# A change to a kernel

A Trainium2 kernel in raw Bass. Each change is traced through the code before it is run; then its result is given, and at the end why.

## The inputs

From the reference program:

~~~python
D_MODEL = 2048
BATCH = 1
SEQ = 512
DEPTH = 1
DEC_BATCH = 1
DEC_SEQ = 64
PAST_LEN = 512
CHUNK = 64
HEAD_DIM = 128
D_A = D_MODEL // 2
N_BLOCKS_A = D_A // HEAD_DIM
H_B = D_MODEL // 4 // HEAD_DIM
H_C = D_MODEL // 4 // HEAD_DIM
D_B = H_B * HEAD_DIM
D_C = H_C * HEAD_DIM
D_MIX = D_A + D_B + D_C
CONV_W = 4
LRU_C = 8.0
N_PREV_CHUNKS = 8
BAND = N_PREV_CHUNKS * CHUNK
REL_CLIP = 256
N_REL = 2 * REL_CLIP + 1
D_FF = 4 * D_MODEL
D_IN = 2 * D_A + 3 * D_B + 3 * D_C + H_C
SPLITS = (D_A, 2 * D_A, 2 * D_A + D_B, 2 * D_A + 2 * D_B, 2 * D_A + 3 * D_B,
          2 * D_A + 3 * D_B + D_C, 2 * D_A + 3 * D_B + 2 * D_C, 2 * D_A + 3 * D_B + 3 * D_C)
ALPHA = (2 * DEPTH) ** 0.25
BETA = (8 * DEPTH) ** -0.25
Q_BLOCK = 128
SCALE = HEAD_DIM ** -0.5
LN_EPS = 1e-5
NEG = -1e30
kernel_name = "hybrid_streaming_encoder_step"
~~~

## The kernel

This version passes the check below. Parts that the changes do not touch are left out, as marked.

~~~python
import concourse.bass as bass
from concourse import mybir
from contextlib import ExitStack
F32, F32R = mybir.dt.float32, mybir.dt.float32r
ALU, ACT, AX = mybir.AluOpType, mybir.ActivationFunctionType, mybir.AxisListType
D, SEQ, DEC, PAST, HD, DA, DFF = 2048, 512, 64, 512, 128, 1024, 8192
TOK, HALF = SEQ + DEC, (SEQ + DEC) // 2
KT = D // 128
NA = DA // 128
NH = 4
CONV = 4
NREL, CLIP = 513, 256
# ... lines 13 to 17 left out
UK, UC = 8, 256
N_IB, N_I = 10, 20
IN_A = ((0, 0), (0, 1), (1, 0), (1, 1)) + tuple((j, g) for g in range(2, 8) for j in range(2)) + ((0, 8), (0, 9), (1, 8), (1, 9))
I_SNAP, I_C00, I_SIG, I_POST, I_COMBO, I_F = N_IB, N_IB, 3 * N_IB, 5 * N_IB, 4, 5
# ... lines 22 to 28 left out
N_SUPER, N_BLOCK = 3, 4
U_SUPER = 7 * N_BLOCK
N_O2, N_1A, N_1B, N_S = 2 * G_O2, 2 * G_1A, 2 * G_1B, 2 * G_S
N_F = N_S + N_SUPER * U_SUPER
N_E = N_F + 5 + 4 * N_BLOCK
# ... lines 34 to 39 left out
LOADS_F = LOADS_S + 3 * N_SUPER
POSTS_F = 6 * (N_ALL - N_BLOCK) + 6
C_O1 = 0
C_O2 = C_O1 + 8
SHIFT = (8, -8)
P_BANK = (6, 7, 4, 5, 6)
# ... lines 46 to 53 stand in the diff
CW = 580
S_AT = SEQ + CONV - 1
S_LEN = [128, 256, 384, SEQ, PAST + DEC]
S_OFF = [0, 128, 384, 768, 1280]
S_ALL = sum(S_LEN)
BW = 640
REV = BW - 1 - CLIP
# ... lines 61 to 68 stand in the diff
            return ctx.enter_context(nc.sbuf_tensor(name, shape, dt))
        def sem(name):
            return ctx.enter_context(nc.semaphore(name))
        class Region:
            def __init__(self):
                self.stack = ExitStack()
            def sb(self, name, shape, dt=F32):
                return self.stack.enter_context(nc.sbuf_tensor(name, shape, dt))
# ... lines 77 to 81 left out
        ident = sb("ident", [128, 128])
        ones = sb("ones", [128, 128])
# ... lines 84 to 87 left out
        last = sb("last", [128, 64])
        sb("behind_last", [64, 128])
        eps = sb("eps", [128, 1])
# ... lines 91 to 95 left out
        RST = sb("row_rstd", [128, 6])
# ... lines 97 to 102 left out
        M = r.sb("band_bias", [128, NH, BW])
        r.close()
        r = Region()
        BF = r.sb("fox_bias", [128, S_ALL])
# ... lines 107 to 112 left out
        CQ = [r.sb(f"c_tile{q}", [128, 2, HALF]) for q in range(2)]
# ... lines 114 to 116 left out
        ST = r.sb("row_stats", [128, 6, 8, 6])
# ... lines 118 to 120 left out
        A10_0, A11_0, A10_1F, SIG2F = (r.sb(n, [128, UK, UC]) for n in ("a10_even", "a11_even", "a10_odd_last", "sigma_last"))
        r.close()
        r = Region()
        E4 = r.sb("x1_e4", [128, KT, TOK], F32R)
# ... lines 125 to 131 stand in the diff
        r.close()
        R = sb("resid", [128, KT, TOK])
        r = Region()
        YH = r.sb("y_hi", [128, KT, TOK], F32R)
# ... lines 136 to 144 left out
        HE6, HB01, HE1 = (r.sb(f"h_{n}", [128, UK, HALF]) for n in ("e6", "b01", "e1"))
        r.close()
        r = Region()
        GR, BR, GQ = r.sb("ln2_g_rows", [128, D]), r.sb("ln2_b_rows", [128, D]), r.sb("ln2_g_quarters", [128, QC4])
# ... lines 149 to 151 left out
        S = r.sb("scores", [128, S_ALL])
# ... lines 153 to 167 left out
        YL = r.sb("y_lo", [128, KT, TOK], F32R)
# ... lines 169 to 172 left out
        r.close()
        r = Region()
        r.sb("x1_e7_hi_too", [128, UK * HALF])
# ... lines 176 to 182 stand in the diff
        r.close()
        r = Region()
        r.sb("h_e7_hi", [128, UK, HALF])
# ... lines 186 to 189 left out
        RAWX = [r.sb(f"raw_extra{s}", [128, UK, UC]) for s in range(2)]
# ... lines 191 to 231 left out
        Y1 = r.sb("y_1", [128, KT, HALF])
        r.close()
        sb("region_h", [128, KT * TOK])
        SSA = sb("ss_a", [128, TOK])
        FRAW = sb("w_forget", [128, KT, NH])
        LZ = sb("lz", [128, 4, NA])
        SUM8 = sb("sum_parts", [2 * NH + 1, NH])
# ... lines 239 to 245 stand in the diff
        A00, S10, S11 = RAW[0], [A10_0, A10_1], [A11_0, RAW[1]]
        HE4, HB10_E = R[:, UK:KT, 0:HALF], R[:, UK:KT, HALF:TOK]
        X1 = dict(b00=R[:, 0:UK, 0:HALF], b01=R[:, 0:UK, HALF:TOK], b10=R[:, UK:KT, 0:HALF], b11=R[:, UK:KT, HALF:TOK])
        HSD = nc.dram_tensor("h_scratch", [N_SB, 128, UK, HALF], F32).ap()
        VS = nc.dram_tensor("v_scratch", [N_ALL, 128, 2, HALF], F32).ap()
        YD = nc.dram_tensor("down_scratch", [2, 128, KT, HALF], F32).ap()
# ... lines 252 to 259 left out
        unit_done = sem("unit_done")
# ... lines 261 to 264 left out
        wf_in, wf_zero, wf_hi, wf_lo = sem("w_forget_in"), sem("w_forget_tail"), sem("w_forget_hi"), sem("w_forget_lo")
# ... lines 266 to 275 left out
        a_done, ti_done, th_done, gi_done = sem("a_done"), sem("ti_done"), sem("th_done"), sem("gi_done")
        xc_done, gp_done, gg_done = sem("first_tap_done"), sem("gelu_poly_done"), sem("gelu_gg_done")
        m2_done, sq_done = sem("m2_done"), sem("sq_done")
        y_done, ss_done = sem("y_done"), sem("ss_done")
# ... lines 280 to 285 left out
        ysq, yss, y_mm, y_sd, y_g = (sem(n) for n in ("ysq", "yss", "y_mm", "y_sd", "y_g"))
# ... lines 287 to 291 left out
        ln_sum, ln_mean, ln_xc, ln_sq, ln_ss, ln_var, ln_sd, ln_rs, ln_scaled, x1_done = (
            sem(f"ln1_{n}") for n in ("sum", "mean", "centred", "squared", "sumsq", "variance", "sd", "rstd", "scaled", "done"))
        xs_out, combo = sem("x1_out"), sem("x1_combination")
        f_hi, f_lo = sem("x1_hi"), sem("x1_lo")
# ... lines 296 to 303 left out
        y0_in = [sem(f"down_rest_in{b}") for b in range(4)]
        part_in = [sem(f"part_in{p}") for p in range(4)]
        vd_out, cd_out = ([sem(f"down_{n}{q}") for q in range(2)] for n in ("v_out", "c_out"))
        d_m0, d_ev = sem("down_first_tile"), [sem(f"down_added{m}") for m in range(2)]
        gb_in, rows_t, rows_c = sem("gain_shift_in"), sem("rows_t"), sem("rows_c")
        stats_done, row_sd, row_rs = sem("stats_done"), sem("row_sd"), sem("row_rstd")
        row_g, row_y, rs_diag = (sem(n) for n in ("row_gain", "row_y", "rstd_diagonal"))
# ... lines 311 to 319 stand in the diff
                self.eng, self.s, self.n, self.base, self.stack = eng, s, 0, 0, []
            def __call__(self, ins):
                ins.then_inc(self.s, 1)
                self.n += 1
                self.eng.wait_ge(self.s, self.base + self.n)
            def enter(self, i, per, times):
                self.stack.append((self.n, self.base, per, times))
# ... lines 327 to 455 left out
        def block_f(b):
            return N_SB + N_BLOCK * N_SUPER + b, N_F + 5 + 4 * b, POSTS_F + 5 * b
        def raw_e(v):
            return RAW[v % 2], raw_in[v % 2], 16 * (LOADS_F + 2 + v // 2 + 1)
        def tile_e(v):
            return 4 * P_E[v][1] + 2 * P_E[v][0]
# ... lines 462 to 468 stand in the diff
            return vd_out[b % 2], 16 * (5 * su + 3 + b // 2)
        def c_free(i, su, b):
            return cd_out[i], 16 * (7 * su + 3 + b)
        block = ctx.enter_context(nc.Block())
        @block.sync
        def _(sp):
# ... lines 475 to 496 left out
            sp.wait_ge(combo, 4)
            sp.wait_ge(f_lo, 4)
# ... lines 499 to 784 left out
            sp.dma_start(HB10_F[:, :, :], h_factor(1, 0, su)).then_inc(part_in[3], 16)
            sp.wait_ge(unit_done, n + 2 + 3)
            sp.wait_ge(lo_done, N_E + 3)
            weights_e(2)
            load_y0(1)
            for v in range(3, 7):
                sp.wait_ge(lo_done, N_E + v - 2 + 3)
# ... lines 792 to 810 stand in the diff
        def _(act):
            chain = Chain(act, act_c)
            load_piece(act, 0, 0)
            def hi_in(u, src):
                act.wait_ge(unit_done, u + 1)
                act.activation(WH[u % 2][:, :, :], src[:, :, :], ACT.Copy).then_inc(hi_done, 1)
# ... lines 817 to 819 left out
            def factor_hi_in(F, src, n):
                act.wait_ge(combo, n)
                act.activation(F[0][:, :, :], src, ACT.Copy).then_inc(f_hi, 1)
            def snapshot_in(a):
# ... lines 824 to 829 left out
                act.activation(VV[q][:, :, :], PS[:, b:b + 2, 0:HALF], ACT.Copy).then_inc(snap, 1)
                act.wait_ge(snap, g + 1)
                act.dma_start(VIN[g], VV[q][:, :, :]).then_inc(va_out[q], 16)
            def store_c00(g):
                act.wait_ge(c00_add, g + 1)
                act.dma_start(in_rows(0, g, 0), CQ[g % 2][:, :, :]).then_inc(ca_out[g % 2], 16)
# ... lines 836 to 845 left out
            for a in range(4, N_I):
# ... lines 847 to 856 left out
                if a == 5:
                    act.wait_ge(vec_t, 1)
                    act.activation(VT1[:, :], PS[:, 6, 0:96], ACT.Copy).then_inc(vec_done, 1)
# ... lines 860 to 1068 left out
            def deviation_c(h):
                act.wait_ge(y_mm, 2 + h)
                act.activation(QR[:, HALF * h:HALF * h + HALF], PS[:, 6 + h, 0:HALF], ACT.Sqrt, bias=eps[:, :],
                               scale=1.0 / (NH * HD)).then_inc(y_sd, 1)
# ... lines 1073 to 1087 left out
            def squares(p, h):
# ... lines 1089 to 1100 left out
            def hi_1a(a):
                buf, landed, count = raw_1a(a)
# ... lines 1103 to 1194 left out
            def hi_a(su, a):
                buf, landed, count = raw_a(su, a)
# ... lines 1197 to 1244 left out
            def first_products(su):
                A = phase_a(su)
                g, _ = sb_down(su, 0)
                for a in range(8):
# ... lines 1249 to 1261 left out
                    act.activation(tile[:, :, :], PS[:, b:b + 2, 0:HALF], ACT.Copy).then_inc(snap, 1)
                    for n, (F, raw) in enumerate(((F7, HE7[:, :, :]), (F6, HE6[:, :, :]), (F5, HE1[:, :, :]), (F4, HE4))):
                        if a == n:
                            act.wait_ge(combo, I_COMBO + 4 * su + 5 + n)
# ... lines 1266 to 1273 left out
            for a in range(5):
# ... lines 1275 to 1283 left out
                act.activation(tile[:, :, :], PS[:, b:b + 2, 0:HALF], ACT.Copy).then_inc(snap, 1)
                if a < 3:
                    act.wait_ge(combo, I_COMBO + 4 * su + 5 + a)
                    factor_hi((F7, F6, F5)[a], (HE7, HE6, HE1)[a][:, :, :])
            def hi_e(v):
                buf, landed, count = raw_e(v)
                act.wait_ge(landed, count)
                act.wait_ge(unit_done, N_E + v + 1)
                act.activation(WH[(v + 1) % 2][:, :, :], buf[:, :, :], ACT.Copy).then_inc(hi_done, 1)
            for b in range(N_BLOCK):
# ... lines 1294 to 1300 left out
                else:
                    hi_e(0)
                    hi_e(1)
                    act.wait_ge(combo, I_COMBO + 4 * su + 8)
                    factor_hi(F4F, HE1[:, :, :])
            def rows_copy(s):
# ... lines 1307 to 1316 stand in the diff
            def row_centred(h, t, n):
                act.wait_ge(row_rs, n)
                r = row_tile(h, t)
# ... lines 1320 to 1350 stand in the diff
            for s, n in ((lo_done, 2), (hi_done, 1), (unit_done, 2), (ev[0], 1), (ev[1], 1), (pv_done, 2), (yv, 1), (bf_done, 1),
                         (va_out[0], 16), (va_out[1], 16), (ca_out[0], 16), (ca_out[1], 16), (c_out[0], 16), (c_out[1], 16),
                         (v_out[1], 16), (d_ev[0], 1), (d_ev[1], 1), (raw_in[0], 32), (raw_in[1], 32)):
                dve.sem_inc(s, n)
            chain(dve.memset(eps[:, :], EPS))
            def lo_in(u, src):
                dve.wait_ge(hi_done, u + 2)
                dve.tensor_tensor(WL[u % 2][:, :, :], src[:, :, :], WH[u % 2][:, :, :].bitcast(F32), ALU.subtract).then_inc(lo_done, 1)
            def first_quarter_in(a):
# ... lines 1360 to 1364 left out
                dve.tensor_tensor(CQ[q][:, :, :], PS[:, b:b + 2, 0:HALF], VV[q][:, :, :], ALU.add).then_inc(c00_add, 1)
            def factor_lo_in(F, src, n):
                dve.wait_ge(f_hi, n)
                dve.tensor_tensor(F[1][:, :, :], src, F[0][:, :, :].bitcast(F32), ALU.subtract).then_inc(f_lo, 1)
            def combine_in(out, a, b, n, minus=False):
                if minus:
                    dve.scalar_tensor_tensor(out, a, -1.0, b, ALU.mult, ALU.subtract).then_inc(combo, 1)
                else:
                    dve.tensor_tensor(out, a, b, ALU.subtract).then_inc(combo, 1)
                dve.wait_ge(combo, n)
# ... lines 1375 to 1579 left out
            def head(hc):
                q, h, par = hc // NH, hc % NH, hc % 2
                def score(i):
                    n = DEC if i == 4 else 128
                    dve.wait_ge(sc, hc * 5 + (i + 1))
                    if q:
                        dve.wait_ge(bf_done, 5 * h + i + 2)
                        bias = BF[0:n, S_OFF[i]:S_OFF[i] + S_LEN[i]]
                    else:
                        at = 0 if i == 4 else 512 - 128 * i
                        bias = one(M, h)[0:n, at:at + S_LEN[i]]
# ... lines 1591 to 1676 left out
            def add_out(v, m):
                h, u = divmod(v, 8)
                dve.wait_ge(*((unit_done, N_O2 + v + 3) if m else (o_m0, v + 1)))
                at = R[:, 2 * u + m, HALF * h:HALF * h + HALF]
# ... lines 1681 to 1683 left out
            def wide(ap):
                return ap.unsqueeze(1).to_broadcast([128, 4, HALF])
# ... lines 1686 to 1843 left out
            def factor_rest(F, raw, n):
                dve.wait_ge(f_hi, I_F + n)
                dve.tensor_tensor(F[1][:, :, :], raw[:, :, :], F[0][:, :, :].bitcast(F32), ALU.subtract).then_inc(f_lo, 1)
# ... lines 1847 to 1987 left out
            def lo_e(v):
                buf, _, _ = raw_e(v)
                dve.wait_ge(hi_done, N_E + v + 2)
                dve.tensor_tensor(WL[(v + 1) % 2][:, :, :], buf[:, :, :], WH[(v + 1) % 2][:, :, :].bitcast(F32), ALU.subtract).then_inc(lo_done, 1)
            for b in range(N_BLOCK):
# ... lines 1993 to 2006 left out
                dve.tensor_tensor(CQ[0][:, :, :], PS[:, 2:4, 0:HALF], VV[q][:, :, :], ALU.add).then_inc(post, 1)
# ... lines 2008 to 2016 left out
                dve.scalar_tensor_tensor(CQ[1][:, :, :], PS[:, 4:6, 0:HALF], -1.0, CQ[0][:, :, :], ALU.mult, ALU.subtract).then_inc(post, 1)
                dve.scalar_tensor_tensor(VV[q][:, :, :], PS[:, 4:6, 0:HALF], -1.0, VV[q][:, :, :], ALU.mult, ALU.subtract).then_inc(post, 1)
# ... lines 2019 to 2021 left out
                else:
                    dve.wait_ge(part_in[0], 16 * (su + 3))
                    dve.wait_ge(post, I_POST + p + 3)
                    dve.tensor_tensor(Y1[:, 14:16, :], Y1[:, 14:16, :], CQ[1][:, :, :], ALU.add).then_inc(y1_added, 1)
                    lo_e(0)
                dve.wait_ge(unit_done, n + 3 + 3)
                dve.tensor_tensor(CQ[0][:, :, :], PS[:, 6:8, 0:HALF], CQ[0][:, :, :], ALU.add).then_inc(post, 1)
                if not final:
                    lo_1b(n + 5, 0, S10F[q])
                else:
                    dve.wait_ge(post, I_POST + p + 5)
                    dve.tensor_tensor(Y1[:, 12:14, :], Y1[:, 12:14, :], CQ[0][:, :, :], ALU.add).then_inc(y1_added, 1)
# ... lines 2034 to 2040 stand in the diff
                for t in range(2):
                    st = dve.bn_stats(out=ST[:, 3 * h + t, u, :], in_=row_tile(h, t)[:, UC * u:UC * u + UC])
# ... lines 2043 to 2049 stand in the diff
                chain(mv)
                chain(dve.bn_aggr(out=MV[0:32, 3 * h + 2, :], in_=ST[0:32, 3 * h + 2, :, :]))
                for q in range(1, 4):
                    dve.tensor_copy(MV[32 * q:32 * q + 32, 3 * h + 2, :], MV[0:32, 3 * h + 2, :])
                for t in range(2):
                    mv = dve.bn_aggr(out=MV[:, 3 * h + t, :], in_=ST[:, 3 * h + t, :, :])
                mv.then_inc(stats_done, 1)
                dve.wait_ge(stats_done, STATS + n)
            def gain(h, t, c):
                r = row_tile(h, t)[:, c]
                dve.scalar_tensor_tensor(r, r, MV[:, 3 * h + t, 0:1], (GQ if t == 2 else GR)[:, c], ALU.subtract, ALU.mult).then_inc(row_g, 1)
            def shift(n, h, t, c):
                r = row_tile(h, t)[:, c]
                dve.wait_ge(row_g, n)
                dve.scalar_tensor_tensor(r, r, RST[:, 3 * h + t:3 * h + t + 1], (BQ if t == 2 else BR)[:, c], ALU.mult, ALU.add).then_inc(row_y, 1)
            def row_rstd(n, h):
                dve.wait_ge(row_sd, ROW_SD + n)
                dve.reciprocal(RST[:, 3 * h:3 * h + 3], RST[:, 3 * h:3 * h + 3]).then_inc(row_rs, 1)
# ... lines 2068 to 2118 stand in the diff
            chain(pool.memset(ident[:, :], 0.0))
            pool.affine_select(out=ident[:, :], in_=ident[:, :], compare_op=ALU.not_equal, fill=1.0, base=0,
                               pattern=[[-1, 128]], channel_multiplier=1).then_inc(const_done, 1)
            pool.memset(ones[:, :], 1.0).then_inc(const_done, 1)
            pool.memset(FW[:, 2 * NH * KT:].bitcast(F32), 0.0).then_inc(wf_zero, 1)
# ... lines 2124 to 2136 left out
            for dst, at, src in rows:
                v = src.rearrange("a (t p) -> (a t) p", p=128)
                pool.dma_start(dst[at:at + v.shape[0], :], v).then_inc(vec_in, 16)
            pool.dma_start(LF[:, 4:8, :], fox_logf.rearrange("(j p) h -> p j h", p=128)).then_inc(vec_in, 16)
            pool.dma_start(SUM8[2 * NH:2 * NH + 1, :], b_forget).then_inc(vec_in, 16)
# ... lines 2142 to 2159 left out
            def gelu_arg(i):
                pool.wait_ge(gp_done, i + 1)
                settle(pool)
                pool.tensor_tensor(AA[:, 0:TOK], AA[:, 0:TOK], GT[:, :], ALU.mult).then_inc(gi_done, 1)
# ... lines 2164 to 2195 left out
            for h in range(NH):
                pool.wait_ge(fb_in, 16 * (h + 1))
                for i in range(5):
                    n = DEC if i == 4 else 128
                    src = flat(FB)[0:n, SEQ:SEQ + PAST + DEC] if i == 4 else flat(FB)[:, 0:S_LEN[i]]
                    at = BF[0:n, S_OFF[i]:S_OFF[i] + S_LEN[i]]
# ... lines 2202 to 2207 left out
            for k in range(KT):
                pool.wait_ge(o_ev[k % 2], k // 2 + 1)
                if k == 0:
                    pool.tensor_copy(NS[:, :], R[:, 0, 0:HALF]).then_inc(ln_sum, 1)
                else:
                    pool.tensor_tensor(NS[:, :], NS[:, :], R[:, k, 0:HALF], ALU.add).then_inc(ln_sum, 1)
                pool.wait_ge(ln_sum, k + 1)
            pool.wait_ge(snap, I_SNAP + 4)
            for h in range(2):
                c = slice(HALF * h, HALF * h + HALF)
                for p in range(4):
                    pool.wait_ge(x1_done, KT * h + 4 * p + 4)
# ... lines 2220 to 2227 left out
            for su in range(N_SUPER):
# ... lines 2229 to 2240 left out
                for b in range(N_BLOCK):
                    g, _ = sb_down(su, b)
                    for count, i, l, tile, out in ((9, 1, 1, CQ[1], cd_out[1]), (11, 0, 1, CQ[0], cd_out[0]), (12, 1, 0, VV[b % 2], vd_out[b % 2])):
                        pool.wait_ge(post, I_POST + 6 * g + count)
                        add_rows(b, i, l, tile, out)
            for a, (j, b) in enumerate(P_F):
                pool.wait_ge(snap, I_SNAP + 2 * N_SB + 8 * N_SUPER + a + 1)
# ... lines 2248 to 2250 left out
                else:
                    pool.wait_ge(*((cd_out[0], 16 * (7 * N_SUPER + 2)) if b else (vd_out[0], 16 * (5 * N_SUPER + 2))))
                add_rows(b, 0, 0, tile, out)
            for b in range(N_BLOCK):
                _, _, p = block_f(b)
                for count, i, l, tile, out in ((3, 1, 1, CQ[1], cd_out[1]), (4, 1, 0, VV[b % 2], vd_out[b % 2]), (5, 0, 1, CQ[0], cd_out[0])):
                    if b < N_BLOCK - 1 or l == 0:
# ... lines 2258 to 2279 stand in the diff
            for _ in range(12):
                pe.transpose(PS[:, 3, 0:128], ident[:, :], ident[:, :])
            def block_product(s, m, k, F, bank, first, final, again=False):
                a, b = WH[s][:, k, 128 * m:128 * m + 128], WL[s][:, k, 128 * m:128 * m + 128]
                for n, (w, x) in enumerate(((a, F[0]), (a, F[1]), (b, F[0]))):
# ... lines 2285 to 2291 left out
            def z_products(n):
# ... lines 2293 to 2295 left out
                else:
                    pe.wait_ge(f_lo, 3)
                for p in range(2):
                    for k in range(KT):
                        F = ((F1, F2), (F7, F3))[n][k // UK]
# ... lines 2301 to 2477 left out
            def lower(v, m, ks):
# ... lines 2479 to 2596 left out
            def first_products(su):
                for a, (j, b) in enumerate(P_A):
                    pe.wait_ge(lo_done, su * U_SUPER + (N_S + a + 3))
                    if a < 2:
                        pe.wait_ge(f_lo, I_F + su * 7 + (8 + a))
# ... lines 2602 to 2612 left out
            for a, (j, b) in enumerate(P_F):
                pe.wait_ge(lo_done, N_F + a + 3)
                if a < 2:
                    pe.wait_ge(f_lo, I_F + su * 7 + 9)
# ... lines 2617 to 2622 left out
            for b in range(N_BLOCK):
                g, n, p = block_f(b)
                for j, (F, bank, before) in enumerate(((F6, 0, 1), (F5, 2, 2), (F7, 4, 4), (F3, 6, 5))):
                    pe.wait_ge(lo_done, n + j + 3)
                    if b == 0:
                        pe.wait_ge(f_lo, I_F + su * 7 + (11, 12, 13, 13)[j])
# ... lines 2629 to 2637 left out
            def rows_transposed(s):
                h, u = STEPS[s]
                b = 4 + 2 * (s % 2)
                if s < 2:
                    for i in range(3):
                        pe.wait_ge(part_in[i], 16 * (su + (4, 3, 3)[i]))
# ... lines 2644 to 2660 stand in the diff
                pe.wait_ge(lo_done, N_E + v + 3)
                if v == 3:
                    pe.wait_ge(f_lo, I_F + su * 7 + 14)
                for m in range(2):
                    if v < 2:
                        pe.wait_ge(post, I_POST + p + (2 if m else 1))
                    else:
# ... lines 2668 to 2699 stand in the diff
    import concourse.bacc as _bacc
    from concourse.bass_utils import run_bass_kernel_spmd as _run
    nc = _bacc.Bacc("TRN2", target_bir_lowering=False, num_devices=1)
    tokens = _np.concatenate([inputs["x_prompt"].reshape(SEQ, D), inputs["x_sample"].reshape(DEC, D)])
    laid_out = {"x": tokens.reshape(TOK, KT, 128).transpose(2, 1, 0)}
# ... lines 2705 to 2710 stand in the diff
        rows, columns = w.shape[-2] // (128 * UK), w.shape[-1] // UC
        laid_out[name] = w.reshape(rows, UK, 128, columns, UC).transpose(0, 3, 2, 1, 4)
    arrays, args = {}, []
    for name in _INS:
        a = _np.ascontiguousarray(laid_out[name] if name in laid_out else inputs[name]).reshape(_IN_SHAPES[name])
        arrays[f"in_{name}"] = a
        args.append(nc.dram_tensor(f"in_{name}", a.shape, F32, kind="ExternalInput").ap())
    for name, shape in _OUT_SHAPES.items():
# ... lines 2719 to 2721 left out
    rows = out["out_projected"].reshape(2 * NA + 6 * NH, 128, TOK).transpose(2, 0, 1)
    lru = out["out_lru"].reshape(128, 2, NA).transpose(1, 2, 0)
    def part(r, t, n):
# ... lines 2725 to 2730 stand in the diff
~~~

## The check

Each version is built for the chip and then run in the instruction-level simulator with its race detector on. The run must end, and the outputs must be finite and agree with the reference within bounds. A version can fail by a data race, a semaphore race, a deadlock, NaN or inf, wrong values, a read of memory that it has not written, or a refusal by the build. The simulator fills memory that was never written with NaN and refuses most reads of bytes that still belong to an earlier tile.

## Change 1, to the kernel above

~~~diff
--- before.py
+++ after.py
@@ -46,8 +46,11 @@
 BLK = UK * HALF
 ROW_T = ((0, 128), (128, 128), (256, 32))
 QC4 = D // 4
-STEPS = [(1, u) for u in range(8)] + [(0, u) for u in (2, 4, 6, 0, 1, 3, 5, 7)]
-AFTER = (((0,), (1,)), ((2,), (3, 4)), ((5,), (6,)), ((7,), (8,)), ((9,), (10,)), ((11,), (12,)), ((13,), (14,)))
+STEPS = [(1, u) for u in range(8)]
+AFTER = (((0, 1), (2, 3)), ((4, 5), (6, 7)))
+EARLY = ((4, 6), (8, 10))
+OUT_ORDER = (0, 2, 12, 4, 6, 14, 8, 10)
+N_EARLY = 4 * 128
 P_F = ((0, 0), (0, 1), (0, 2), (0, 3), (1, 0))
 P_E = ((0, 1), (0, 2), (0, 3), (1, 0), (1, 1), (1, 2), (1, 3))
 XW = 584
@@ -61,8 +64,8 @@
 EW = 768
 def encoder_step(nc, x, state_conv, state_lru, band_k, band_v, fox_k, fox_v, fox_logf,
                  w_in, w_f, w_conv, b_conv, w_ra, b_ra, w_rx, b_rx, lam, rel_bias, b_forget, g_mix, w_out,
-                 ln1_g, ln1_b, w_up, w_down, ln2_g, ln2_b,
-                 y_prompt, y_sample, IN, lru, p_fl, s_fl):
+                 ln1_g, ln1_b, w_up, w_down, ln2_g, ln2_b, ln2_columns,
+                 y_first, y_rest, IN, lru, p_fl, s_fl):
     ctx = ExitStack()
     with ctx:
         def sb(name, shape, dt=F32):
@@ -125,7 +128,8 @@
         r.close()
         r = Region()
         ROWS_1 = r.sb("y_rows_1", [128, 2, D])
-        ROWQ = [r.sb(f"y_rows_rest_{h}", [128, QC4]) for h in range(2)]
+        ROWQ = r.sb("y_rows_rest", [128, QC4])
+        r.sb("y_rows_gap_too", [128, QC4])
         BQ = r.sb("ln2_b_quarters", [128, QC4])
         r.sb("y_rows_gap", [128, QC4])
         HB10_F = r.sb("h_b10_last", [128, UK, HALF])
@@ -176,7 +180,7 @@
         X1A = [r.sb(f"x1_alpha{n}", [128, 4, HALF]) for n in range(2)]
         r.close()
         r = Region()
-        Y0, ROWS_0 = r.sb("y_0", [128, KT, HALF]), r.sb("y_rows_0", [128, 2, D])
+        Y0, SQ0 = r.sb("y_0", [128, KT, HALF]), r.sb("y_0_squared", [128, KT, HALF])
         r.close()
         r = Region()
         F7, F3 = ([r.sb(f"x1_{n}_{p}", [128, UK, HALF], F32R) for p in ("hi", "lo")] for n in ("e7", "b11"))
@@ -239,7 +243,10 @@
         gelu0, half = sb("gelu_0", [128, 1]), sb("half", [128, 1])
         PS = ctx.enter_context(nc.psum_tensor("psum", [128, 8, 512], F32))
         PSF = PS[:, :, :].rearrange("p b c -> p (b c)")
-        DIAG = [HB10_F[:, k, 0:128] for k in range(2)]
+        DIAG = HB10_F[:, 1, 0:128]
+        SD0, RS0, DSQ, VAR0, NDELTA = (HB10_F[:, k, :] for k in range(2, 7))
+        SUM0, DSUM = CQ
+        G2, B2 = last[:, 16:32], last[:, 32:48]
         F4 = [E4[:, UK:KT, HALF:TOK], E4[:, UK:KT, 0:HALF]]
         QB, QC, QT, QR = YF[:, KT - 1, :], QF[0], KF[0], VF[0]
         S10F, F4F = [A10_0, A10_1F], F5
@@ -311,9 +318,13 @@
         out_rows, out_rows_p = sem("out_rows"), sem("out_rows_first")
         x1_in, ya_out, ysq_a, ya_in, s4_in = y0_in, row_sd, rs_diag, (y1_added, stats_done), xs_out
         row_z = snap
+        l2_sum, l2_mm, l2_d, l2_sq, l2_fold, l2_var, l2_sd, l2_rs, l2_z = ln_sum, ln_mean, ln_xc, ln_sq, ln_ss, ln_var, ln_sd, ln_rs, ln_scaled
+        SUM_2, MM_2, D_2, SQ_2, FOLD_2, VAR_2, SD_2, RS_2, Z_2 = 18, 2, 8, 4, 6, 2, 2, 2, 8
+        l2_part, l2_n, l2_c, l2_cp, l2_zp, l2_out = gi_done, ysq, yss, ss_done, wf_zero, sq_done
+        PART_2, N_2, C_2, CP_2, ZP_2, OUT_2 = 8, 9, 5, 8, 3, 8
         piece_in = [stores, out_rows] + [sem(f"w_piece_in{p}") for p in (2, 3)]
         piece_mm = sem("w_piece_multiplied")
-        Y0_IN, STORED, GB_IN, DIAG_AT, ROW_SD, STATS = 16 + 16, 32, 160, 1 + NA, 16 * NA, 16
+        Y0_IN, STORED, GB_IN, DIAG_AT, ROW_SD, STATS = 16 + 16, 32, 16 * 11, 1 + NA, 16 * NA, 16
         ROW_Z = I_SNAP + 2 * N_SB + 8 * N_SUPER + len(P_F)
         class Chain:
             def __init__(self, eng, s):
@@ -462,7 +473,7 @@
         def tile_f(a):
             return tile_a(N_SUPER, a, 0) if a < 4 else (CQ[a % 2], cd_out[a % 2], 16 * (7 * N_SUPER + 2))
         def row_tile(h, t):
-            return ROWQ[h][:, :] if t == 2 else (ROWS_0, ROWS_1)[h][:, t, :]
+            return ROWQ[:, :] if t == 2 else ROWS_1[:, t, :]
         def rest_at(u):
             return slice(32 * (u // 2), 32 * (u // 2) + 32), slice(UC * (u % 2), UC * (u % 2) + UC)
         def v_free(su, b):
@@ -792,19 +803,23 @@
                 weights_e(v)
                 if v < 6:
                     load_y0((v - 1) % 4)
+                if v == 4:
+                    sp.wait_ge(combo, I_COMBO + 4 * su + 8)
+                    sp.dma_start(GR[:, :], ln2_g.to_broadcast([128, D])).then_inc(gb_in, 16)
+                    sp.dma_start(BR[:, :], ln2_b.to_broadcast([128, D])).then_inc(gb_in, 16)
+                    for q in range(4):
+                        p, c = slice(32 * q, 32 * q + 32), slice(QC4 * q, QC4 * q + QC4)
+                        sp.dma_start(GQ[p, :], ln2_g[:, c].to_broadcast([32, QC4])).then_inc(gb_in, 16)
+                        sp.dma_start(BQ[p, :], ln2_b[:, c].to_broadcast([32, QC4])).then_inc(gb_in, 16)
+                    sp.dma_start(last[:, 16:48], ln2_columns.rearrange("p n k -> p (n k)")).then_inc(gb_in, 16)
             sp.wait_ge(row_y, 1)
-            sp.dma_start(y_prompt[288:416, :], ROWS_1[:, 0, :]).then_inc(out_rows, 16)
-            sp.wait_ge(rows_c, 16 + 4)
-            sp.dma_start(y_prompt[416:512, :], ROWS_1[0:96, 1, :]).then_inc(out_rows, 16)
-            sp.dma_start(y_sample[0:32, :], ROWS_1[96:128, 1, :]).then_inc(out_rows, 16)
-            sp.wait_ge(row_y, 2)
-            for q in range(4):
-                sp.dma_start(y_prompt[256:288, QC4 * q:QC4 * q + QC4], ROWQ[0][32 * q:32 * q + 32, :]).then_inc(out_rows, 16)
-            for c in range(2):
-                at = slice(D // 2 * c, D // 2 * c + D // 2)
-                sp.wait_ge(row_y, 2 + c + 1)
-                sp.dma_start(y_prompt[0:128, at], ROWS_0[:, 0, at]).then_inc(out_rows, 16)
-            sp.wait_ge(out_rows, 16 * 13 + STORED)
+            sp.dma_start(y_rest[0:128, :], ROWS_1[:, 0, :]).then_inc(out_rows, 16)
+            sp.wait_ge(rows_c, 8 + 4)
+            sp.dma_start(y_rest[128:256, :], ROWS_1[:, 1, :]).then_inc(out_rows, 16)
+            for n, k in enumerate(OUT_ORDER):
+                sp.wait_ge(l2_out, OUT_2 + 2 * n + 2)
+                sp.dma_start(y_first[:, k:k + 2, :], Y0[:, k:k + 2, :]).then_inc(out_rows, 16)
+            sp.wait_ge(out_rows, 16 * 10 + STORED)
             sp.wait_ge(out_rows_p, 16 * 4)
             sp.wait_ge(stores, 16 * 3 + STORED)
         @block.scalar
@@ -1307,10 +1322,9 @@
                 h, u = STEPS[s]
                 c, b = slice(UC * u, UC * u + UC), 4 + 2 * (s % 2)
                 act.wait_ge(rows_t, s + 1)
-                big = (ROWS_0, ROWS_1)[h][:, 0:2, c]
-                act.activation(big, PS[:, b, :].rearrange("p (t c) -> p t c", t=2), ACT.Copy)
+                act.activation(ROWS_1[:, 0:2, c], PS[:, b, :].rearrange("p (t c) -> p t c", t=2), ACT.Copy)
                 p, c = rest_at(u)
-                act.activation(ROWQ[h][p, c], PS[0:32, b + 1, 0:UC], ACT.Copy).then_inc(rows_c, 1)
+                act.activation(ROWQ[p, c], PS[0:32, b + 1, 0:UC], ACT.Copy).then_inc(rows_c, 1)
             def row_sds(n, h):
                 act.wait_ge(stats_done, STATS + n)
                 act.activation(RST[:, 3 * h:3 * h + 3], MV[:, 3 * h:3 * h + 3, 1], ACT.Sqrt, bias=eps[:, :]).then_inc(row_sd, 1)
@@ -1320,31 +1334,49 @@
                 act.activation(r, r, ACT.Identity, bias=NM[:, 3 * h + t:3 * h + t + 1], scale=RST[:, 3 * h + t:3 * h + t + 1]).then_inc(row_z, 1)
             def rstd_diagonal(h, n):
                 act.wait_ge(row_rs, n)
-                act.activation(DIAG[h], ident[:, :], ACT.Identity, scale=RST[:, 3 * h + 1:3 * h + 2]).then_inc(rs_diag, 1)
-            def tile_copy(n, h, c):
-                act.wait_ge(rows_t, 16 + n + 1)
-                act.activation((ROWS_0, ROWS_1)[h][:, 1, 512 * c:512 * c + 512], PS[:, 4 * (1 - h) + c, :], ACT.Copy).then_inc(rows_c, 1)
+                act.activation(DIAG, ident[:, :], ACT.Identity, scale=RST[:, 3 * h + 1:3 * h + 2]).then_inc(rs_diag, 1)
+            def tile_copy(c):
+                act.wait_ge(rows_t, 8 + c + 1)
+                act.activation(ROWS_1[:, 1, 512 * c:512 * c + 512], PS[:, c, :], ACT.Copy).then_inc(rows_c, 1)
+            def y0_square(k, n, *ready):
+                for s, count in ready:
+                    act.wait_ge(s, count)
+                act.activation(SQ0[:, k:k + n, :], Y0[:, k:k + n, :], ACT.Square).then_inc(l2_sq, 1)
             for v in range(7):
-                if v == 5:
+                if v == 4:
                     rstd_diagonal(1, 2)
                     row_centred(1, 2, 2)
-                for s in AFTER[v][0]:
+                for s in AFTER[v][0] if v < 2 else ():
                     rows_copy(s)
                 if v < 5:
                     hi_e(v + 2)
-                for s in AFTER[v][1]:
+                for s in AFTER[v][1] if v < 2 else ():
                     rows_copy(s)
-                if v == 4:
+                if v == 2:
+                    y0_square(4, 2, (l2_d, D_2 + 1))
+                elif v == 3:
                     row_sds(1, 1)
-            rows_copy(15)
-            row_sds(2, 0)
+                    y0_square(8, 2, (l2_d, D_2 + 2))
+                    y0_square(12, 2, (l2_d, D_2 + 3))
+                elif v == 4:
+                    y0_square(0, 4, (l2_d, D_2 + 4))
+                    y0_square(6, 2, (d_ev[0], 1 + 5), (d_ev[1], 1 + 5))
+                elif v == 5:
+                    y0_square(10, 2, (d_ev[0], 1 + 6), (d_ev[1], 1 + 6))
+                elif v == 6:
+                    y0_square(14, 1, (d_ev[0], 1 + 7))
+                    y0_square(15, 1, (d_ev[1], 1 + 7))
+            act.wait_ge(l2_mm, MM_2 + 2)
+            act.activation(NDELTA, PS[:, 5, 0:HALF], ACT.Copy, scale=-1.0 / D).then_inc(l2_n, 1)
+            act.activation(DSQ, PS[:, 5, 0:HALF], ACT.Square, scale=1.0 / D).then_inc(l2_n, 1)
+            act.wait_ge(l2_var, VAR_2 + 1)
+            act.activation(SD0, VAR0, ACT.Sqrt, bias=eps[:, :]).then_inc(l2_sd, 1)
             for c in range(4):
-                tile_copy(c, 1, c)
-            rstd_diagonal(0, 3)
-            for c in range(4):
-                tile_copy(4 + c, 0, c)
-                act.wait_ge(rows_c, 20 + c + 1)
-                act.dma_start(y_prompt[128:256, 512 * c:512 * c + 512], ROWS_0[:, 1, 512 * c:512 * c + 512]).then_inc(out_rows, 16)
+                tile_copy(c)
+            for k in OUT_ORDER:
+                act.wait_ge(*((l2_zp, ZP_2 + 1 + (k - 12) // 2) if k >= 12 else (l2_z, Z_2 + 1 + k // 4)))
+                for t in range(k, k + 2):
+                    act.activation(Y0[:, t, :], Y0[:, t, :], ACT.Identity, bias=B2[:, t:t + 1], scale=G2[:, t:t + 1]).then_inc(l2_out, 1)
         @block.vector
         def _(dve):
             chain = Chain(dve, dve_c)
@@ -2034,7 +2066,6 @@
                     dve.wait_ge(part_in[3], 16 * (2 * su + 3))
                     combine(HE1[:, :, :], HE1[:, :, :], HB10_F[:, :, :], 4 * su + 8, minus=True)
                     lo_e(1)
-                    factor_rest(F4F, HE1, 7 * su + 14)
             def row_stats(s):
                 h, u = STEPS[s]
                 dve.wait_ge(rows_c, s + 1)
@@ -2043,7 +2074,7 @@
                 chain(st)
             def rest_stats(h, n, s):
                 dve.wait_ge(rows_c, s + 1)
-                chain(dve.bn_stats(out=ST[:, 3 * h + 2, n, :], in_=ROWQ[h][:, UC * n:UC * n + UC]))
+                chain(dve.bn_stats(out=ST[:, 3 * h + 2, n, :], in_=ROWQ[:, UC * n:UC * n + UC]))
             def row_means(n, h):
                 for q in range(1, 4):
                     mv = dve.tensor_copy(ST[0:32, 3 * h + 2, 2 * q:2 * q + 2, :], ST[32 * q:32 * q + 32, 3 * h + 2, 0:2, :])
@@ -2068,51 +2099,87 @@
                 dve.wait_ge(row_rs, 2 * n - 1)
                 if h:
                     dve.scalar_tensor_tensor(NM[:, 3:6], MV[:, 3:6, 0], -1.0, RST[:, 3:6], ALU.mult, ALU.mult).then_inc(row_rs, 1)
-            def add_y0(v):
+            def add_y0(v, m):
                 i, b = P_E[v]
+                dve.wait_ge(*((unit_done, N_E + v + 3) if m else (d_m0, v + 1)))
+                dve.wait_ge(y0_in[b], Y0_IN)
+                if v >= 4:
+                    dve.wait_ge(l2_d, D_2 + v - 3)
+                at = Y0[:, tile_e(v) + m, :]
+                dve.tensor_tensor(at, at, PS[:, 2 * m + v % 2, 0:HALF], ALU.subtract if i else ALU.add).then_inc(d_ev[m], 1)
+            def y0_shifted(n, b):
+                dve.wait_ge(l2_mm, MM_2 + 1)
+                dve.wait_ge(y0_in[b], Y0_IN)
                 for m in range(2):
-                    dve.wait_ge(*((unit_done, N_E + v + 3) if m else (d_m0, v + 1)))
-                    dve.wait_ge(y0_in[b], Y0_IN)
-                    at = Y0[:, tile_e(v) + m, :]
-                    dve.tensor_tensor(at, at, PS[:, 2 * m + v % 2, 0:HALF], ALU.subtract if i else ALU.add).then_inc(d_ev[m], 1)
-            for v in range(4):
-                add_y0(v)
-                lo_e(v + 2)
-                for s in ((0,), (1, 2), (3, 4, 5), (6, 7))[v]:
-                    row_stats(s)
+                    dve.wait_ge(d_ev[m], 1 + (b if b else 4))
+                t = Y0[:, 4 * b:4 * b + 4, :]
+                dve.scalar_tensor_tensor(t, wide(PS[:, 4, 0:HALF]), -1.0 / N_EARLY, t, ALU.mult, ALU.add).then_inc(l2_d, 1)
+                dve.wait_ge(l2_d, D_2 + n)
+            def y0_centred(k, n, count):
+                t, delta = Y0[:, k:k + n, :], PS[:, 5, 0:HALF].unsqueeze(1).to_broadcast([128, n, HALF])
+                dve.scalar_tensor_tensor(t, delta, -1.0 / D, t, ALU.mult, ALU.add).then_inc(l2_c, 1)
+            def y0_scaled(k, centred, n):
+                t = Y0[:, k:k + 4, :]
+                dve.wait_ge(l2_c, C_2 + centred)
+                dve.tensor_tensor(t, t, wide(RS0), ALU.mult).then_inc(l2_z, 1)
+            add_y0(0, 0)
+            add_y0(0, 1)
+            lo_e(2)
+            for s in range(4):
+                row_stats(s)
+            add_y0(1, 0)
+            add_y0(1, 1)
+            lo_e(3)
+            for s in range(4, 8):
+                row_stats(s)
             for n in range(2):
                 rest_stats(1, n, 6 + n)
+            add_y0(2, 0)
+            add_y0(2, 1)
+            y0_shifted(1, 1)
+            lo_e(4)
             row_means(1, 1)
-            add_y0(4)
+            add_y0(3, 0)
+            y0_shifted(2, 2)
+            add_y0(3, 1)
+            lo_e(5)
+            y0_shifted(3, 3)
+            row_rstd(1, 1)
+            add_y0(4, 0)
+            y0_shifted(4, 0)
+            add_y0(4, 1)
             lo_e(6)
-            row_stats(8)
-            row_rstd(1, 1)
             dve.wait_ge(gb_in, GB_IN)
             gain(1, 0, slice(0, D))
-            add_y0(5)
-            row_stats(9)
-            row_stats(10)
+            add_y0(5, 0)
             shift(1, 1, 0, slice(0, D))
-            row_stats(11)
-            row_stats(12)
-            rest_stats(0, 0, 11)
-            row_stats(13)
-            add_y0(6)
+            add_y0(5, 1)
             gain(1, 1, slice(0, D))
-            row_stats(14)
-            row_stats(15)
-            rest_stats(0, 1, 15)
-            row_means(2, 0)
-            lower, upper = slice(0, D // 2), slice(D // 2, D)
-            gain(0, 1, lower)
-            row_rstd(2, 0)
-            gain(0, 1, upper)
-            gain(0, 2, slice(0, QC4))
-            gain(0, 0, lower)
-            gain(0, 0, upper)
-            shift(5, 0, 2, slice(0, QC4))
-            shift(6, 0, 0, lower)
-            shift(7, 0, 0, upper)
+            add_y0(6, 0)
+            dve.wait_ge(l2_part, PART_2 + 1)
+            chain(dve.tensor_tensor(DSUM[:, 0, :], DSUM[:, 0, :], DSUM[:, 1, :], ALU.add))
+            dve.wait_ge(d_ev[0], 1 + 7)
+            dve.tensor_tensor(DSUM[:, 0, :], DSUM[:, 0, :], Y0[:, 14, :], ALU.add).then_inc(l2_fold, 1)
+            dve.wait_ge(l2_part, PART_2 + 2)
+            chain(dve.tensor_tensor(SQ0[:, 4, :], SQ0[:, 4, :], SQ0[:, 5, :], ALU.add))
+            dve.wait_ge(l2_sq, SQ_2 + 7)
+            dve.tensor_tensor(SQ0[:, 4, :], SQ0[:, 4, :], SQ0[:, 14, :], ALU.add).then_inc(l2_fold, 1)
+            add_y0(6, 1)
+            dve.wait_ge(l2_mm, MM_2 + 2)
+            y0_centred(0, 4, 1)
+            dve.wait_ge(l2_n, N_2 + 2)
+            dve.wait_ge(l2_mm, MM_2 + 3)
+            dve.scalar_tensor_tensor(VAR0, PS[:, 6, 0:HALF], 1.0 / D, DSQ, ALU.mult, ALU.subtract).then_inc(l2_var, 1)
+            y0_centred(4, 1, 2)
+            dve.wait_ge(l2_sd, SD_2 + 1)
+            dve.reciprocal(RS0, SD0).then_inc(l2_rs, 1)
+            dve.wait_ge(l2_rs, RS_2 + 1)
+            y0_scaled(0, 1, 1)
+            y0_centred(5, 3, 3)
+            y0_scaled(4, 3, 2)
+            y0_centred(10, 2, 4)
+            dve.wait_ge(l2_cp, CP_2 + 3)
+            y0_scaled(8, 4, 3)
         @block.gpsimd
         def _(pool):
             chain = Chain(pool, pool_c)
@@ -2258,22 +2325,51 @@
                         pool.wait_ge(post, I_POST + p + count)
                         add_rows(b, i, l, tile, out)
             pool.wait_ge(combo, I_COMBO + 4 * N_SUPER + 8)
-            pool.wait_ge(unit_done, N_E + 2 + 3)
-            pool.dma_start(GR[:, :], ln2_g.to_broadcast([128, D])).then_inc(gb_in, 16)
-            pool.dma_start(BR[:, :], ln2_b.to_broadcast([128, D])).then_inc(gb_in, 16)
+            pool.wait_ge(f_hi, I_F + 7 * N_SUPER + 14)
+            pool.tensor_tensor(F4F[1][:, :, :], HE1[:, :, :], F4F[0][:, :, :].bitcast(F32), ALU.subtract).then_inc(f_lo, 1)
+            def arrived(v):
+                for m in range(2):
+                    pool.wait_ge(d_ev[m], 1 + v + 1)
+            def added(out, a, b):
+                return pool.tensor_tensor(out, a, b, ALU.add)
+            def y0(k):
+                return Y0[:, k:k + 2, :]
+            squares = SQ0[:, 4:6, :]
+            total = DSUM[:, :, :]
+            arrived(1)
+            chain(added(SUM0[:, :, :], *(Y0[:, a:b, :] for a, b in EARLY)))
+            added(SUM0[:, 0, :], SUM0[:, 0, :], SUM0[:, 1, :]).then_inc(l2_sum, 1)
+            pool.wait_ge(l2_sq, SQ_2 + 2)
+            chain(added(squares, squares, SQ0[:, 8:10, :]))
+            pool.wait_ge(l2_sq, SQ_2 + 3)
+            chain(added(squares, squares, SQ0[:, 12:14, :]))
+            pool.wait_ge(l2_d, D_2 + 4)
+            chain(added(total, y0(12), y0(0)))
+            chain(added(total, total, y0(2)))
+            pool.wait_ge(l2_sq, SQ_2 + 4)
+            chain(added(squares, squares, SQ0[:, 0:2, :]))
+            chain(added(squares, squares, SQ0[:, 2:4, :]))
+            arrived(4)
+            chain(added(total, total, y0(6)))
+            pool.wait_ge(l2_sq, SQ_2 + 5)
+            chain(added(squares, squares, SQ0[:, 6:8, :]))
+            pool.wait_ge(gb_in, GB_IN)
+            pool.wait_ge(row_z, ROW_Z + 1)
+            chain(pool.tensor_tensor(ROWQ[:, :], ROWQ[:, :], GQ[:, :], ALU.mult))
+            arrived(5)
+            added(total, total, y0(10)).then_inc(l2_part, 1)
+            pool.wait_ge(l2_sq, SQ_2 + 6)
+            added(squares, squares, SQ0[:, 10:12, :]).then_inc(l2_part, 1)
+            chain(pool.tensor_tensor(ROWQ[:, :], ROWQ[:, :], BQ[:, :], ALU.add))
             for q in range(4):
-                p, c = slice(32 * q, 32 * q + 32), slice(QC4 * q, QC4 * q + QC4)
-                pool.dma_start(GQ[p, :], ln2_g[:, c].to_broadcast([32, QC4])).then_inc(gb_in, 16)
-                pool.dma_start(BQ[p, :], ln2_b[:, c].to_broadcast([32, QC4])).then_inc(gb_in, 16)
-            def gain_and_shift(h, n):
-                r = ROWQ[h][:, :]
-                pool.wait_ge(row_z, ROW_Z + n)
-                chain(pool.tensor_tensor(r, r, GQ[:, :], ALU.mult))
-                chain(pool.tensor_tensor(r, r, BQ[:, :], ALU.add))
-            pool.wait_ge(gb_in, GB_IN)
-            gain_and_shift(1, 1)
-            for q in range(4):
-                pool.dma_start(y_sample[32:64, QC4 * q:QC4 * q + QC4], ROWQ[1][32 * q:32 * q + 32, :]).then_inc(out_rows_p, 16)
+                pool.dma_start(y_rest[256:288, QC4 * q:QC4 * q + QC4], ROWQ[32 * q:32 * q + 32, :]).then_inc(out_rows_p, 16)
+            pool.wait_ge(l2_n, N_2 + 1)
+            for n, k in enumerate((12, 14, 8)):
+                pool.tensor_tensor(y0(k), y0(k), NDELTA.unsqueeze(1).to_broadcast([128, 2, HALF]), ALU.add).then_inc(l2_cp, 1)
+            pool.wait_ge(l2_rs, RS_2 + 1)
+            for n, k in enumerate((12, 14)):
+                pool.wait_ge(l2_cp, CP_2 + n + 1)
+                pool.tensor_tensor(y0(k), y0(k), RS0.unsqueeze(1).to_broadcast([128, 2, HALF]), ALU.mult).then_inc(l2_zp, 1)
         @block.tensor
         def _(pe):
             pe.wait_ge(const_done, 3)
@@ -2644,17 +2740,12 @@
                     pe.wait_ge(post, I_POST + POSTS_F + 5 * (N_BLOCK - 1) + 4 + s)
                 else:
                     pe.wait_ge(rows_c, s - 1)
-                if s == 11:
-                    pe.wait_ge(y0_in[0], Y0_IN)
-                elif h == 0:
-                    for m in range(2):
-                        pe.wait_ge(d_ev[m], s - (8 if s < 11 else 9) + 2)
-                elif u >= 6:
+                if u >= 6:
                     pe.wait_ge(y1_added, 16 + 2)
                 for n, (t0, w) in enumerate(ROW_T):
                     for m in range(2):
                         at = 256 * (n % 2) + 128 * m
-                        tt = pe.transpose(PS[0:w, b + n // 2, at:at + 128], (Y0, Y1)[h][:, 2 * u + m, t0:t0 + w], ident[:, :])
+                        tt = pe.transpose(PS[0:w, b + n // 2, at:at + 128], Y1[:, 2 * u + m, t0:t0 + w], ident[:, :])
                 tt.then_inc(rows_t, 1)
             _, _, p = block_f(N_BLOCK - 1)
             for v, (i, _) in enumerate(P_E):
@@ -2668,32 +2759,39 @@
                         pe.wait_ge(d_ev[m], v)
                     mm = half_products((v + 1) % 2, m, F4F if i else F2, 2 * m + v % 2)
                     mm.then_inc(unit_done if m else d_m0, 1)
-                    for s in AFTER[v][m]:
+                    for s in AFTER[v][m] if v < 2 else ():
                         rows_transposed(s)
-            rows_transposed(15)
-            for m in range(2):
-                pe.wait_ge(d_ev[m], len(P_E) + 1)
+                    if (v, m) == (2, 0):
+                        pe.wait_ge(rows_c, 7)
+                        pe.wait_ge(l2_sum, SUM_2 + 1)
+                        pe.matmul(PS[:, 4, 0:HALF], ones[:, :], SUM0[:, 0, :], start=True, stop=True).then_inc(l2_mm, 1)
+            pe.wait_ge(l2_fold, FOLD_2 + 1)
+            pe.matmul(PS[:, 5, 0:HALF], ones[:, :], DSUM[:, 0, :], start=True, stop=False)
+            pe.wait_ge(d_ev[1], 1 + len(P_E))
+            pe.matmul(PS[:, 5, 0:HALF], ones[:, :], Y0[:, 15, :], start=False, stop=True).then_inc(l2_mm, 1)
+            pe.wait_ge(rows_c, 8)
+            pe.wait_ge(l2_fold, FOLD_2 + 2)
+            pe.matmul(PS[:, 6, 0:HALF], ones[:, :], SQ0[:, 4, :], start=True, stop=False)
+            pe.wait_ge(l2_sq, SQ_2 + 8)
+            pe.matmul(PS[:, 6, 0:HALF], ones[:, :], SQ0[:, 15, :], start=False, stop=True).then_inc(l2_mm, 1)
             pe.wait_ge(gb_in, GB_IN)
-            for h in (1, 0):
-                if h == 0:
-                    pe.wait_ge(rows_c, 16)
-                for c in range(4):
-                    pe.matmul(PS[:, 4 * (1 - h) + c, :], ident[:, :], BR[:, 512 * c:512 * c + 512], start=True, stop=False)
-                pe.wait_ge(rs_diag, DIAG_AT + 1 - h)
-                for c in range(4):
-                    pe.wait_ge(row_g, 2 if h else 3 if c < 2 else 4)
-                    pe.matmul(PS[:, 4 * (1 - h) + c, :], DIAG[h], (ROWS_0, ROWS_1)[h][:, 1, 512 * c:512 * c + 512], start=False, stop=True).then_inc(rows_t, 1)
+            for c in range(4):
+                pe.matmul(PS[:, c, :], ident[:, :], BR[:, 512 * c:512 * c + 512], start=True, stop=False)
+            pe.wait_ge(rs_diag, DIAG_AT + 1)
+            pe.wait_ge(row_g, 2)
+            for c in range(4):
+                pe.matmul(PS[:, c, :], DIAG, ROWS_1[:, 1, 512 * c:512 * c + 512], start=False, stop=True).then_inc(rows_t, 1)
 _INS = ["x", "state_conv", "state_lru", "cache_band_k", "cache_band_v", "cache_fox_k", "cache_fox_v",
         "cache_fox_logf", "w_in", "w_forget", "w_conv", "b_conv", "w_rg_a", "b_rg_a", "w_rg_x", "b_rg_x", "lru_lambda", "rel_bias",
-        "b_forget", "g_mix", "w_out", "ln1_g", "ln1_b", "w_up", "w_down", "ln2_g", "ln2_b"]
+        "b_forget", "g_mix", "w_out", "ln1_g", "ln1_b", "w_up", "w_down", "ln2_g", "ln2_b", "ln2_columns"]
 _IN_SHAPES = {
     "x": (128, KT, TOK), "state_conv": (CONV - 1, DA), "state_lru": (1, DA),
     "cache_band_k": (NH, HD, PAST), "cache_band_v": (NH, 128, 4, HD), "cache_fox_k": (NH, HD, PAST),
     "cache_fox_v": (NH, 128, 4, HD), "cache_fox_logf": (PAST, NH), "w_in": (2, F_COL // UC, 128, UK, UC), "w_forget": (128, KT, NH), "w_conv": (CONV, DA),
     "b_conv": (1, DA), "w_rg_a": (NA, HD, HD), "b_rg_a": (1, DA), "w_rg_x": (NA, HD, HD), "b_rg_x": (1, DA),
     "lru_lambda": (1, DA), "rel_bias": (NH, NREL), "b_forget": (1, NH), "g_mix": (1, D), "w_out": (2, D // UC, 128, UK, UC),
-    "ln1_g": (1, D), "ln1_b": (1, D), "w_up": (2, DFF // UC, 128, UK, UC), "w_down": (8, D // UC, 128, UK, UC), "ln2_g": (1, D), "ln2_b": (1, D)}
-_OUT_SHAPES = {"y_prompt": (SEQ, D), "y_sample": (DEC, D), "projected": (2 * NA + 6 * NH, 128, TOK), "lru": (128, 2 * NA),
+    "ln1_g": (1, D), "ln1_b": (1, D), "w_up": (2, DFF // UC, 128, UK, UC), "w_down": (8, D // UC, 128, UK, UC), "ln2_g": (1, D), "ln2_b": (1, D), "ln2_columns": (128, 2, KT)}
+_OUT_SHAPES = {"y_first": (128, KT, HALF), "y_rest": (HALF, D), "projected": (2 * NA + 6 * NH, 128, TOK), "lru": (128, 2 * NA),
                "p_logf": (SEQ, NH), "s_logf": (DEC, NH)}
 def kernel(**inputs):
     import numpy as _np
@@ -2705,6 +2803,7 @@
     for name in ("band", "fox"):
         laid_out[f"cache_{name}_k"] = inputs[f"cache_{name}_k"].reshape(PAST, NH, HD).transpose(1, 2, 0)
         laid_out[f"cache_{name}_v"] = inputs[f"cache_{name}_v"].reshape(4, 128, NH, HD).transpose(2, 1, 0, 3)
+    laid_out["ln2_columns"] = _np.stack([inputs[f"ln2_{n}"].reshape(KT, 128).T for n in "gb"], axis=1)
     w_in = inputs["w_in"].reshape(D, D_IN)
     laid_out["w_forget"] = w_in[:, F_COL:].reshape(KT, 128, NH).transpose(1, 0, 2)
     for name, w in (("w_in", w_in[:, 0:F_COL]), ("w_out", inputs["w_out"]), ("w_up", inputs["w_up"]), ("w_down", inputs["w_down"])):
@@ -2725,6 +2824,7 @@
         conv = rows[t.stop - CONV + 1:t.stop, 0:NA].reshape(1, 1, CONV - 1, DA)
         heads = [rows[t, 2 * NA + NH * i:2 * NA + NH * i + NH].reshape(1, 1, n, NH, HD) for i in (1, 2, 4, 5)]
         return [conv, lru[r].reshape(1, 1, DA)] + heads + [out[("out_p_logf", "out_s_logf")[r]].reshape(1, 1, n, NH)]
-    returned = [out["out_y_prompt"].reshape(1, SEQ, D), out["out_y_sample"].reshape(1, DEC, D)]
+    y = _np.concatenate([out["out_y_first"].reshape(128, KT, HALF).transpose(2, 1, 0).reshape(HALF, D), out["out_y_rest"].reshape(HALF, D)])
+    returned = [y[0:SEQ].reshape(1, SEQ, D), y[SEQ:TOK].reshape(1, DEC, D)]
     returned += part(0, slice(0, SEQ), SEQ) + part(1, slice(SEQ, TOK), DEC)
     return tuple(_np.ascontiguousarray(a) for a in returned)
~~~

### Trace

1. Hunks in order.
- STEPS/AFTER shrink to eight row steps. EARLY, OUT_ORDER and N_EARLY=512 are new.
- Signature: `ln2_columns` in; `y_first`, `y_rest` out.
- ROWQ becomes one tile; a gap keeps BQ at its offset.
- SQ0 (18432 B) replaces ROWS_0 (16384 B) behind Y0.
- DIAG, SD0, RS0, DSQ, VAR0, NDELTA are rows of HB10_F. SUM0/DSUM are CQ. G2/B2 are `last[:, 16:48]`.
- The l2_* names alias earlier semaphores with bases. GB_IN is 176.
- sp loads gains and shifts at v==4 and stores Y0.
- ACT adds Y0 squares, NDELTA/DSQ, SD0 and the final affine.
- DVE adds shifts, centring, folds and scaling, and drops the last factor_rest.
- Pool takes that factor_rest and adds sums and part of centring and scaling.
- PE drops the half-0 transposes and adds ones-matmuls into banks 4, 5, 6.
- The host adds `ln2_columns` and reassembles y.

2. Tile order. P_E gives tile_e = 4, 8, 12, 2, 6, 10, 14 for v=0..6. d_ev starts at 1, so unit v is added at v+2. `arrived(1)` waits for 3: tiles 4,5,8,9 are final. Their SUM0 goes through ones and is divided by 512.

3. Is DSUM missing tiles 4,5,8,9? Pool sums 12,0,2,6,10 in pairs; DVE folds 14; PE adds 15. The shift was the mean of exactly 4,5,8,9, so their shifted sum is zero. Tiles 6,7 are shifted before v=4 adds to them (`l2_d >= D_2+1`), 10,11 before v=5 (+2), 14,15 before v=6 (+3); addition commutes. The sum is right.

4. Squares. ACT counts: tile 4→1, 8→2, 12→3, 0..3→4, 6→5, 10→6, 14→7, 15→8. Pool waits for 2,3,4,5,6, DVE for 7, PE for 8, each matching its operand. Variance is PS6/D − (delta/D)², which agrees with the shifted data.

5. Row transposes and banks. Even s uses banks 4,5 and odd s uses 6,7. At (v,m)=(2,0) PE waits `rows_c, 7`, so s=6 has left 4,5 before bank 4 is overwritten. Bank 6 follows `rows_c, 8`. For s=2 the wait is rows_c 1, for s=7 it is 6; ACT's copies 0,1 / 2,3 / 4,5 / 6,7 feed these without a cycle.

6. Deadlock across engines? At v=2 PE needs l2_sum, from Pool after d_ev 3 and f_hi 14; DVE has issued add_y0(1) by then. DVE's y0_shifted(1,1) needs that matmul only. ACT v=3 hi_e(5) needs unit 3, which needs lo_e(3), already issued, and Pool's f_lo 14, issued before its sums. row_sds precedes y0_square(8), so DVE's row_rstd is served. add_y0(3) needs y0_in[0], loaded at sp v=5 after lo_e(3). v=6 needs lo_e(6), preceded by hi_e(6) in ACT v=4. No cycle.

7. Moved f_lo increment: Pool waits combo 8 and f_hi 14. The earlier DVE increments precede combo 8 on DVE's strict FIFO. hi_e(1) precedes factor_hi and waits for all earlier units, so F5 is free. Reading HE1 after the combo is ordered.

8. GR/BR/GQ load. Before, Pool waited `unit_done, N_E + 2 + 3`, the end of v=2, the last unit that reads F2. Now sp waits lo_done N_E+5 and combo 8. lo_e(2) follows hi_e(2), whose wait is only for unit 0. Units 1 and 2 may be running. Do GR, BR, GQ (18432 B, exactly one hi/lo pair) overlie F2? The lines placing F2 are left out, so this is a possible data race, not established. gb_in counts 2+8+1=11 DMAs, 176, correct. What else uses `last[:, 16:48]` is unseen too.

9. Y0/SQ0 placement: SQ0 covers what appears to be F3's span; F3's last printed use is block_f's j=3. The first SQ0 write is ACT v=2, after that. CQ as SUM0/DSUM: Pool starts after d_ev 3, issued by DVE after its last reads of CQ for Y1. HB10_F rows are written after combo 8. These hold.

10. Bank 5 after the total. PE ends with `stop=True).then_inc(l2_mm, 1)`, giving MM_2+2. Who wakes on that?
ACT: `act.wait_ge(l2_mm, MM_2 + 2)` and then two activations reading `PS[:, 5, 0:HALF]`.
DVE: after add_y0(6,1), `dve.wait_ge(l2_mm, MM_2 + 2)` and then `y0_centred(0, 4, 1)`, whose delta is `PS[:, 5, 0:HALF]` broadcast over four tiles.
Does anything separate them? DVE's `l2_n, N_2 + 2` wait stands after y0_centred(0,4,1), too late for it. ACT waits for nothing from DVE until l2_var. So both engines read bank 5, all four quadrants, released by one increment. The Trainium skill's PSUM page states that two engines on one bank and quadrant at once collide, ScalarE read against VectorE read included, with wrong data for readers. DVE's read is 4×288 elements, over a microsecond, while ACT's two are short, so they overlap. Nothing closes this.

11. Later bank 5 reads, y0_centred(4,1), (5,3) and (10,2), come after l2_n 2, so ACT is finished. Bank 6 is read by DVE only. Bank 4 is read by DVE only, as rows_copy(7) is in 6,7. Banks 0..3 get BR products after `d_ev[1] >= 8`, and DVE's queue order covers the m=0 adds.

12. Centring and scaling coverage: DVE centres 0–3, 4, 5–7, 10–11; Pool centres 12,14,8 in pairs: all sixteen. Scaling: DVE 0,4,8 fours (cp 3 waited), Pool 12,14. Pool writes tile 14 after l2_n 1, itself after the last square on ACT's FIFO and after PE's read of tile 15. OUT_ORDER waits match the z and zp counts. G2/B2 are covered through gb_in waits on DVE and Pool. Output DMAs: 2+8=10 on out_rows, 4 on out_rows_p.

13. Legality: Pool touches only SBUF; DVE takes one PSUM input per instruction; fp32 matmuls use fp32 operands. No refusal appears.

14. Weighing: arithmetic, counts and order otherwise hold. The first fault met on every schedule is the unordered ACT and DVE access to bank 5. Behind it stands the possible GR-over-F2 write, which would come earlier if the hidden layout puts them together. Both belong to the same class. The doubt is whether the detector reports read against read. The forecast is a race or bank conflict.

Verdict before the run: it fails with a data race (chance of passing: 40 in 100).

### Result

The version failed with a data race.

~~~text
PsumBankConflict: PSUM bank conflict (core 0): Activation READ(psum) and the earlier DVE READ(psum) both use PSUM bank 5, partitions 0-31, and nothing orders them: the earlier instruction is DVE instruction #1275 and engine Activation is only synchronized with DVE instructions through #1274.
Prior Instruction I-6033 : DVE TensorScalarPtr wait:S[ln1_mean]>=4 out=[dt.float32@y_0_set:[[4608, 128], [1, 1152]]] in=[dt.float32@psum_set+2560:[[4096, 128], [0, 4], [1, 288]], -0.00048828125, dt.float32@y_0_set:[[4608, 128], [1, 1152]]] op0=AluOpType.mult reverse0=False op1=AluOpType.add reverse1=False apply_transpose=False is_tensor_scalar_addr=False is_scalar_tensor_tensor=True is_tensor_tensor_scan=False negate_second_output=False  update:S[yss]++1
Current Instruction I-3211 : ACT Activation wait:S[ln1_mean]>=4 out=[dt.float32@h_b10_last_set+1728:[[2304, 128], [1, 288]]] in=[dt.float32@psum_set+2560:[[4096, 128], [1, 288]], 0, -0.00048828125, 0] func=ActivationFunctionType.Copy  update:S[ysq]++1
~~~

## Trying a fix

Step 10 found this fault. Prior instruction I-6033, DVE #1275, is `y0_centred(0, 4, 1)` incrementing `yss`; current I-3211 is the ACT Copy into `NDELTA` incrementing `ysq`. Both wait on `ln_mean` at 4, `MM_2 + 2`. DVE must wait for ACT's second bank 5 read.

~~~diff
--- before.py
+++ after.py
@@ -2167,6 +2167,6 @@
             add_y0(6, 1)
             dve.wait_ge(l2_mm, MM_2 + 2)
+            dve.wait_ge(l2_n, N_2 + 2)
             y0_centred(0, 4, 1)
-            dve.wait_ge(l2_n, N_2 + 2)
             dve.wait_ge(l2_mm, MM_2 + 3)
             dve.scalar_tensor_tensor(VAR0, PS[:, 6, 0:HALF], 1.0 / D, DSQ, ALU.mult, ALU.subtract).then_inc(l2_var, 1)
~~~

With `l2_n` at `N_2 + 2`, both ACT reads of bank 5 are complete before any DVE centring reads it. ACT needs only PE's total, whose folds and last add stand earlier in DVE's queue, so no cycle arises. No count changes. Remaining doubts are semaphore bases and overlays resting on left-out lines, and the final scaling and stores, which the first fault may have kept from being checked. Chance of passing: 82 in 100.

The patched version deadlocked.

~~~text
DeadlockException: Deadlock detected!
simulate(): machine quiescent with 17 timeline(s) still parked — deadlock:
  core 0 I-20393: parked on SemWait { wait: SyncWait { sync_type: semaphore, id: 249, ant_name: Some("rstd_diagonal"), wait_mode: sem_ge_imm, wait_value: Some(10), wait_reg: None }, receive_overhead_ns: 12 }
  core 0 I-20408: parked on SemWait { wait: SyncWait { sync_type: semaphore, id: 97, ant_name: Some("barrier_Pool_Activation_PE_DVE_SP_release"), wait_mode: sem_ge_imm, wait_value: Some(1), wait_reg: None }, receive_overhead_ns: 11 }
  core 0 I-20412: parked on SemWait { wait: SyncWait { sync_type: semaphore, id: 96, ant_name: Some("barrier_Pool_Activation_PE_DVE_SP_gather"), wait_mode: sem_ge_imm, wait_value: Some(4), wait_reg: None }, receive_overhead_ns: 8 }
[cut]
~~~

### A second try, on top of the first

The run no longer reports the bank 5 conflict, so the first cause held and another fault now shows. The message, which is cut, parks I-20393 on `rstd_diagonal` at 10; I-20408 and I-20412 wait at barriers. The only printed wait for that count is PE's `rs_diag, DIAG_AT + 1`, with `DIAG_AT` = 1 + 8 = 9. The old wait, `DIAG_AT + 1 - h`, asked 9 for half 1 and 10 for half 0. The change dropped `rstd_diagonal(0, 3)` but kept half 0's count. ACT's remaining `rstd_diagonal(1, 2)` likely brings 9. PE never finishes the tile products, so ACT's `tile_copy` and everything behind it stay parked. PE has to wait for `DIAG_AT`. The neighbouring counts `row_g` 2, `rows_t` 9 to 12 and `rows_c` 12 match their increments.

~~~diff
--- before.py
+++ after.py
@@ -2778,5 +2778,5 @@
             for c in range(4):
                 pe.matmul(PS[:, c, :], ident[:, :], BR[:, 512 * c:512 * c + 512], start=True, stop=False)
-            pe.wait_ge(rs_diag, DIAG_AT + 1)
+            pe.wait_ge(rs_diag, DIAG_AT)
             pe.wait_ge(row_g, 2)
             for c in range(4):
~~~

The lowered count is the one that half 1 used before the change, and it still covers the single write of `DIAG`. PE then releases `tile_copy`, the final ACT affine and sp's stores. Each copy follows the product that reads its columns. What remains is code that has not yet run: the last waits on `l2_z`, `l2_zp` and `l2_out`, whose bases rest partly on left-out lines, and the output values. Chance of passing: 86 in 100.

The patched version passed the check.

The pass confirms both causes. The `l2_n` wait ran alone first, and the bank conflict did not return; the `DIAG_AT` count ran only on top of it. The patched version was not run on a chip. Both edits cure: DVE's first centring now starts only after both of ACT's bank 5 reads, and PE's wait asks for a count that the increments reach. The `l2_mm` wait in front is now implied. The count of 9, partly inferred from left-out lines, proved reachable.

## Why change 1 failed

The deciding rule is on the Trainium skill's PSUM page: two engines must not use one bank and quadrant together, even for two reads. The race is in new code, so the passing kernel had no protection to lose. A chip would be harmed where the reads overlap: colliding ScalarE and VectorE reads mostly return wrong data, with status 1004.

The second fault has its own rule: a wait for at least a count is met only if the increments reach that count. It needs no cycle to hang.

The trace in hindsight. Step 10 decided the first fault, with the pair, the bank and the missing order.

Step 6 looked for cycles and did not recount `rs_diag`, so its "No cycle" was true but fell short as an answer to its own question about deadlock. Step 14's "counts and order otherwise hold" was false. The first try's run showed the hang, once the bank conflict no longer ended the run before it.

Steps 8 and 9 rested on left-out placements. The patched version keeps the early GR/BR/GQ load that step 8 doubted, so the simulator found no race there; that does not settle it for a chip.

To carry over. When a second engine comes to use a PSUM bank, check that something orders the two engines' accesses in every quadrant they share, reads included. When one of two mirrored calls is removed, recount the remaining increments against each wait's constant.
